# A change to a kernel

A Trainium2 kernel in raw Bass. Each change is traced through the code before it is run; then its result is given, and at the end why.

## The inputs

From the reference program:

~~~python
D_MODEL = 1024
BATCH = 1
SEQ = 256
DEPTH = 2
N_MEM = 256
RMS_EPS = 1e-6
MAX_POS_OFFSET = 1024
MASK_VALUE = -1e30
SSM_GROUPS = 32
SSM_GROUP_CH = 16
SSM_WIDTH = SSM_GROUPS * SSM_GROUP_CH
SSM_STATE = 64
MLA_HEADS = 8
MLA_Q_RANK = 512
MLA_KV_RANK = 256
MLA_NOPE = 64
MLA_ROPE = 32
MLA_V = 64
MLA_WIDTH = MLA_HEADS * MLA_V
ROPE_THETA = 10000.0
Q_BLOCK = 128
HG_HEADS = 4
HG_DK = 128
HG_DV = 128
HG_WIDTH = HG_HEADS * HG_DK
HG_CHUNK = 64
X_HEADS = 4
X_HEAD_DIM = 128
X_WIDTH = X_HEADS * X_HEAD_DIM
D_FF = -(-(8 * D_MODEL) // (3 * 256)) * 256
N_BRANCH = 3
IN_SPLITS = [SSM_WIDTH, MLA_Q_RANK, MLA_KV_RANK, MLA_ROPE,
             HG_HEADS * HG_DK, HG_HEADS * HG_DK, HG_HEADS * HG_DV, HG_HEADS * HG_DV,
             N_BRANCH * D_MODEL]
D_IN = sum(IN_SPLITS)
HEAD_DIM = 64
SWA_Q_HEADS = 8
SWA_KV_HEADS = 2
WINDOW = 128
BLOCK = 128
DIFF_HEADS = 4
DIFF_QK_DIM = 64
DIFF_V_DIM = 2 * DIFF_QK_DIM
D_FF_2 = ((8 * D_MODEL // 3 + 127) // 128) * 128
EPS = 1e-6
def setup_inputs(seed=0):
    out = dict(first_inputs(seed))
    for name, value in second_inputs(seed + 1).items():
        if name != "x":
            out[name + "_2"] = value
    return out
def setup_inputs(seed=0):
    import zlib
    import numpy as np
    out = dict(_drawn_inputs(seed))
    spreads = {}
    factors = {'ssm_lam_re': 8.0,
     'ssm_lam_im': 2.754,
     'ssm_b_re': 3.882,
     'ssm_b_im': 3.739,
     'ssm_c_re': 3.892,
     'ssm_c_im': 3.839,
     'ssm_log_step': 2.934,
     'mla_q_norm': 6.066,
     'norm_cross': 5.526,
     'norm_mem': 2.714,
     'qn_a_2': 8.0,
     'kn_a_2': 8.0,
     'sink_2': 8.0,
     'qn_b_2': 5.236,
     'kn_b_2': 5.571,
     'lk2_2': 3.676,
     'subln_2': 3.592,
     'g_ffn_2': 3.082,
     'conv_b_2': 4.446}
    for name, (base, spread) in spreads.items():
        noise = np.random.default_rng([zlib.crc32(name.encode()), seed]).standard_normal(out[name].shape)
        drawn = base * np.exp(spread * noise) if base else spread * noise
        out[name] = __import__('jax').numpy.asarray(drawn.astype(out[name].dtype))
    for name, factor in factors.items():
        out[name] = (out[name] * factor).astype(out[name].dtype)
    return out
~~~

## The kernel

This version passes the check below. Parts that the changes do not touch are left out, as marked.

~~~python
# ... lines 1 to 3 stand in the diff
from concourse import mybir
ALU = mybir.AluOpType
ACT = mybir.ActivationFunctionType
F32 = mybir.dt.float32
F32R = mybir.dt.float32r
I32 = mybir.dt.int32
U8 = mybir.dt.uint8
AX_X = mybir.AxisListType.X
P = 128
S = 256
TT = S // P
DM = 1024
KT = DM // P
DEPTH = 2
# ... lines 18 to 24 left out
QD = NOPE + ROPE
# ... lines 26 to 28 left out
FT = DFF // P
# ... lines 30 to 32 left out
SWQ, SWKV, DFH = 8, 2, 4
HD = 64
QK_UNITS = [[(0, 8, 0)], [(512, 2, 1), (768, 4, 2)], [(1024, 4, 2), (1280, 4, 3)], [(1536, 4, 3)]]
NU = len(QK_UNITS)
RSLOTS = 4
# ... lines 38 to 40 left out
BANKS = 8
def build(nc, T, out):
# ... lines 43 to 55 stand in the diff
        HG = sb("HG", [P, TT, 512])
        UT = sb("UT", [P, 4, S])
        OT = sb("OT", [P, 8, S])
        PB = sb("PB", [P, 2048])
        W = sb("W", [P, RSLOTS, WCOLS])
        WH = sb("WH", [P, HSLOTS, WCOLS], F32R)
        WL = sb("WL", [P, HSLOTS, WCOLS], F32R)
        IDENT = sb("IDENT", [P, P])
        MASK = sb("MASK", [P, TT, S])
# ... lines 65 to 83 left out
        SINK = sb("SINK", [P, DEPTH, SWQ])
        LAM = sb("LAM", [P, DEPTH, 4])
        SST = sb("SST", [P, 14, 32])
        BT = sb("BT", [P, 4, 2, P])
# ... lines 88 to 96 stand in the diff
        banks = [ctx.enter_context(nc.psum_tensor(f"bank{i}", [P, 512], F32)) for i in range(BANKS)]
        class Sems:
# ... lines 99 to 104 left out
        sem = Sems()
# ... lines 106 to 136 left out
        proj2 = A[:, 0:4608].rearrange("p (t n) -> p t n", t=TT)
        qkT = TB[:, 0:15 * S].rearrange("p (k t) -> p k t", t=S)
# ... lines 139 to 144 stand in the diff
                    for v in (PB[:, 0:512], PB[:, 512:1024], M[:, c:c + 512], M[:, c + 512:c + 1024])]
                   for c in (0, 2048)]
# ... lines 147 to 154 left out
        NR1 = n
        NR2 = 4 * FT
# ... lines 157 to 162 stand in the diff
        R1 = M[:, 0:128]
        R2 = [M[:, 128:256], M[:, 256:384]]
# ... lines 165 to 173 left out
        group = {}
# ... lines 175 to 178 left out
        split_before = {}
# ... lines 180 to 183 left out
        def ahead(name):
            upto = split_before[name]
            while (upto < len(splits) and upto < split_before[name] + AHEAD
                   and splits[upto][0] < chunk_before[name] + RSLOTS):
                upto += 1
            return upto
        def wait_full(eng, name, split_to=None):
# ... lines 191 to 194 left out
        def bank(name):
            return banks[group[name][0]]
        def wait_freed(eng, name):
            b, n = group[name]
            eng.wait_ge(sem[f"bank_free{b}"], n)
# ... lines 200 to 206 stand in the diff
        def p_buf(tag, i):
            return Pm2[i % 4] if tag == "a2" else Pm[i % 4]
        def t_buf(tag, i):
            return PT[(i // 2) % 2] if tag == "a2" and i >= SWQ else PT[i % 2]
# ... lines 211 to 214 left out
        def low_done(m):
            who = splits[m][1]
            return f"low_{who}", sum(1 for _, w in splits[:m + 1] if w == who)
# ... lines 218 to 228 stand in the diff
                    pe.wait_ge(sem[f"bank_free{b}"], use - 1)
                return banks[b]
# ... lines 231 to 236 stand in the diff
            def chunk(name, srcs, k, cols, low="dve"):
# ... lines 238 to 263 left out
            def product(out, a, b, at_a, at_b, start, stop):
                if not isinstance(a, (list, tuple)):
                    return pe.matmul(out, at_a(a), at_b(b), start=start, stop=stop, skip_group_check=True)
                for i, (x, y) in enumerate(((0, 0), (0, 1), (1, 0))):
# ... lines 268 to 274 stand in the diff
                    need_rows(act, k0 + kstep)
# ... lines 276 to 282 left out
                    if k0 + kstep == K:
# ... lines 284 to 289 stand in the diff
            def wide_steps(tag, wname, l, act, K, low="dve"):
# ... lines 291 to 359 left out
            fresh = []
# ... lines 361 to 367 stand in the diff
                ps = begin(tag, "s", m)
                for tt in range(TT):
                    ins = pe.matmul(ps[:, tt * S:tt * S + S], qT[:, tt * P:tt * P + P], kT,
                                    start=(tt == 0), stop=(tt == TT - 1), skip_group_check=True)
                end(ins, tag, "s", m)
            def probs_T(tag, m):
                ps = begin(tag, "t", m)
                for kt in range(TT):
                    for tt in range(TT):
                        ins = pe.transpose(ps[:, kt * S + tt * P:kt * S + tt * P + P],
                                           p_buf(tag, m[1])[:, tt, kt * P:kt * P + P], IDENT[:, :])
                end(ins, tag, "t", m)
# ... lines 380 to 443 left out
            def to_T(tag, src, tiles, wait=None):
# ... lines 445 to 453 left out
            for l in range(DEPTH):
# ... lines 455 to 535 left out
                to_T(("hoT", l), lambda tt, h: HV[:, tt, h * P:h * P + P], 4, wait=(sem["ho_ready"], 2 * (l + 1)))
# ... lines 537 to 554 left out
                for h in range(HEADS + 3):
# ... lines 556 to 559 left out
                    if 2 <= h < HEADS + 2:
                        pe.wait_ge(sem["probs"], probs_at["mla", l, h - 2])
# ... lines 562 to 567 left out
                to_T(("mg", l), lambda tt, k: merged[:, tt, k * P:k * P + P], KT, wait=(sem["merged"], 4 * (l + 1)))
# ... lines 569 to 578 left out
                for h in range(XH + 3):
                    if h < XH:
                        scores("cross", (l, h), cqT[:, h, :], ckT[:, h, :])
                    if 2 <= h < XH + 2:
                        pe.wait_ge(sem["probs"], probs_at["cross", l, h - 2])
# ... lines 584 to 643 left out
            for l in range(DEPTH):
# ... lines 645 to 650 left out
                def qk_T(unit, js):
                    pe.wait_ge(sem["roped2"], NU * l + unit + 1)
                    for j in js:
                        ps = begin("qk2", l, j)
                        for k in range(2):
# ... lines 656 to 729 stand in the diff
                input_from("hT", nrm)
# ... lines 731 to 735 left out
        def low_parts(eng, who, done, upto):
            for m in range(done[0], min(upto, len(splits))):
                n, low = splits[m]
# ... lines 739 to 748 left out
        def _(sp):
            sp.dma_start(X[:, :, :], T["x"][0].rearrange("(t p) n -> p t n", p=P)).then_inc(sem["x_rows"], 16)
            def param(dst, src, **how):
                sp.dma_start(dst, src, **how).then_inc(sem["params"], 16)
# ... lines 753 to 760 left out
            def later(dst, src, **how):
                sp.dma_start(dst, src, **how).then_inc(sem["params_later"], 16)
# ... lines 763 to 786 left out
            for n, (name, srcs, k, cols) in enumerate(chunks):
# ... lines 788 to 799 left out
                for i, src in enumerate(srcs):
                    sp.dma_start(dst[:, :, i * part:(i + 1) * part], src).then_inc(sem[f"w_full{n % RSLOTS}"], 16)
            for tt in range(TT):
                for h in range(2):
                    wait_freed(sp, ("f2d", DEPTH - 1, tt, h))
# ... lines 805 to 807 left out
        def _(pool):
            count = [0]
            def link(ins):
                count[0] += 1
                ins.then_inc(sem["pool_chain"], 1)
                pool.wait_ge(sem["pool_chain"], count[0])
            def signal(ins, name, value):
                ins.then_inc(sem[name], 1)
                pool.wait_ge(sem[name], value)
# ... lines 817 to 851 left out
            def split_to(m):
                low_parts(pool, "pool", lows, m)
# ... lines 854 to 887 left out
            wait_full(pool, ("co", DEPTH - 1, XH - 1))
# ... lines 889 to 895 left out
            signal(pool.affine_select(out=MASK[:, :, :], in_=MASK[:, :, :], compare_op=ALU.is_ge, fill=NEG,
                                    base=128, pattern=[[-P, TT], [1, S]], channel_multiplier=-1), "band", 1)
# ... lines 898 to 907 stand in the diff
                    signal(pool.tensor_tensor(v, v, NHALF[:, 0:2], ALU.pow), "yb_rstd", DFH * l + g + 1)
# ... lines 909 to 912 left out
        def _(act):
            count = [0]
            def link(ins):
                count[0] += 1
                ins.then_inc(sem["act_chain"], 1)
                act.wait_ge(sem["act_chain"], count[0])
            def signal(ins, name, value):
                ins.then_inc(sem[name], 1)
                act.wait_ge(sem[name], value)
            def free_after(ins, *name):
                b, n = group[name]
                ins.then_inc(sem[f"bank_free{b}"], 1)
                act.wait_ge(sem[f"bank_free{b}"], n)
# ... lines 926 to 941 left out
            def full(*name):
                wait_full(act, name, split_to)
# ... lines 944 to 949 left out
            def sums_of(n, version):
                split_to(split_before[(*version, TT - 1, 1)])
                for tt in range(TT):
                    for h in range(2):
                        cols = slice(h * 512, h * 512 + 512)
# ... lines 955 to 957 left out
            def norm_rows(n, src, dst=XN):
                split_to(ahead(("hT", n, 0)) - 1)
# ... lines 960 to 965 stand in the diff
                        full("hT", n, k // 2)
                    signal(copy(HTH[:, k, :], bank(("hT", n, k // 2))[:, (k % 2) * S:(k % 2) * S + S],
                                gain(name, l, k, KT)), "ht_high", next_ht())
            def evict(dst, *name, width=512, func=ACT.Copy, scale=1.0):
                full(*name)
                free_after(act.activation(dst, bank(name)[:, 0:width], func, scale=scale), *name)
# ... lines 972 to 980 stand in the diff
                        link(ins)
                    p = p_buf(tag, i)[:, tt, :]
                    ins = act.activation(p, p, ACT.Exp, bias=NMX[:, i % 4, tt:tt + 1], accum_out=SUM[:, i % 4, tt:tt + 1])
                signal(ins, "exps", map_at[tag, *m])
            def aff_high(tag, l):
                for k in range(FT):
# ... lines 987 to 990 left out
                    else:
                        act.wait_ge(*down_used(tag, l, k - KT))
# ... lines 993 to 995 left out
            def high_of(k, n, *name):
                split_to(max(split_before[name], ahead(name) - 1))
                wait_full(act, name)
                highs_done[0] += 1
                signal(copy(HTH[:, k:k + n, :].rearrange("p a b -> p (a b)"), bank(name)[:, 0:n * S]),
                       "in_high", highs_done[0])
            def take_PT(tag, m, i):
                evict(t_buf(tag, i).rearrange("p a b -> p (a b)"), tag, "t", m)
# ... lines 1004 to 1032 left out
            def setup_rest():
                act.wait_ge(sem["setup_dve"], 2 * DEPTH)
# ... lines 1035 to 1042 left out
            for l in range(DEPTH):
# ... lines 1044 to 1192 left out
                    signal(act.activation(aff[:, f, :], bank(("ff", l, f))[:, 0:S], ACT.Silu),
                           "ffn_gate", FT * l + f + 1)
# ... lines 1195 to 1200 stand in the diff
                else:
                    for tt in range(TT):
                        act.wait_ge(sem["x_final"], tt + 1)
                        ins = act.activation(XN[:, tt, :], X[:, tt, :], ACT.Square, accum_out=SSQ[:, nrm, tt:tt + 1])
                    signal(ins, "ssq", nrm + 1)
# ... lines 1206 to 1212 stand in the diff
                            full("p2", l, j, tt)
                            if NU * l + j >= 2:
                                act.wait_ge(sem["qk_ssq"], NU * l + j - 1)
                            n = 64 * sum(u[1] for u in QK_UNITS[j]) if j == NU - 1 else 512
# ... lines 1217 to 1245 stand in the diff
                nrm += 1
                def conv_silu(f):
                    act.wait_ge(sem["conv_taps"], FT * l + f + 1)
                    signal(act.activation(aff[:, f, :], aff[:, f, :], ACT.Silu), "conv_silu", FT * l + f + 1)
                for f in range(FT):
                    full("f2", l, f)
                    wcol = lambda j: PAR[:, C2 + l * NR2 + j * FT + f:C2 + l * NR2 + j * FT + f + 1]
                    signal(act.activation(aff[:, f, :], bank(("f2", l, f))[:, 0:S], ACT.Identity, scale=wcol(1),
                                          bias=wcol(3)), "conv_mid", FT * l + f + 1)
# ... lines 1255 to 1259 left out
        def _(dve):
            count = [0]
            def link(ins):
                count[0] += 1
                ins.then_inc(sem["dve_chain"], 1)
                dve.wait_ge(sem["dve_chain"], count[0])
            def signal(ins, name, value):
                ins.then_inc(sem[name], 1)
                dve.wait_ge(sem[name], value)
            def free_after(ins, *name):
                b, n = group[name]
                ins.then_inc(sem[f"bank_free{b}"], 1)
                dve.wait_ge(sem[f"bank_free{b}"], n)
            lows = [0]
            def split_to(upto):
                low_parts(dve, "dve", lows, upto)
            def full(*name):
                wait_full(dve, name, split_to)
            tt_ = dve.tensor_tensor
            ts_ = dve.tensor_scalar
            stt = dve.scalar_tensor_tensor
            ht_count = [0]
            def norm_rows(n, src, dst=XN):
# ... lines 1283 to 1288 stand in the diff
                        ht_count[0] += 2
# ... lines 1290 to 1300 left out
            def low_of(k, n, *name):
                lows_done[0] += 1
                part = lambda t: t[:, k:k + n, :].rearrange("p a b -> p (a b)")
                split_to(max(split_before[name], ahead(name) - 1))
                dve.wait_ge(sem["in_high"], lows_done[0])
                free_after(tt_(part(HTL), bank(name)[:, 0:n * S], part(HTH).bitcast(F32), ALU.subtract), *name)
# ... lines 1307 to 1319 left out
                link(tt_(t, t, shape_tmp, ALU.subtract))
# ... lines 1321 to 1326 stand in the diff
                p = p_buf(tag, i)
# ... lines 1328 to 1331 left out
                nm = NMX[:, i % 4, :]
                if sink is None:
                    signal(dve.tensor_reduce(nm, p, AX_X, ALU.max, negate=True), "row_max", map_at[tag, *m])
# ... lines 1335 to 1337 left out
            def normalize(tag, m, i):
                dve.wait_ge(sem["exps"], map_at[tag, *m])
                link(dve.reciprocal(SUM[:, i % 4, :], SUM[:, i % 4, :]))
                for tt in range(TT):
                    ins = ts_(p_buf(tag, i)[:, tt, :], p_buf(tag, i)[:, tt, :], SUM[:, i % 4, tt:tt + 1], None, ALU.mult)
                    if tt == 0:
                        link(ins)
                signal(ins, "probs", probs_at[tag, *m])
# ... lines 1346 to 1673 left out
            dve.wait_ge(sem["band"], 1)
# ... lines 1675 to 1680 stand in the diff
                nrm += 1
                for c, (trig, half) in enumerate(((0, 0), (0, 1), (1, 0), (1, 1))):
                    for kind in range(4):
# ... lines 1684 to 1690 stand in the diff
                    signal(dve.tensor_reduce(ssq.rearrange("p (t h) -> p t h", t=TT),
                                             sq2[u % 2][:, :, 0:nh * HD].rearrange("p t (h d) -> p t h d", d=HD),
# ... lines 1693 to 1698 stand in the diff
                        v = proj2[:, :, c0:c0 + n * HD].rearrange("p t (h d) -> p t h d", d=HD)
                        h0 = (c0 - 512 * u) // HD
# ... lines 1701 to 1706 stand in the diff
                                          .broadcast_to([P, TT, n, 32]) for c in range(4)]
# ... lines 1708 to 1716 left out
                        if n == 2:
# ... lines 1718 to 1762 stand in the diff
                nrm += 1
# ... lines 1764 to 1792 left out
~~~

## The check

Each version is built for the chip and then run in the instruction-level simulator with its race detector on. The run must end, and the outputs must be finite and agree with the reference within bounds. A version can fail by a data race, a semaphore race, a deadlock, NaN or inf, wrong values, a read of memory that it has not written, or a refusal by the build. The simulator fills memory that was never written with NaN and refuses most reads of bytes that still belong to an earlier tile.

## Change 1, to the kernel above

~~~diff
--- before.py
+++ after.py
@@ -1,3 +1,4 @@
+import itertools
 from contextlib import ExitStack
 import numpy as np
 import concourse.bass as bass
@@ -43,13 +44,16 @@
     with ExitStack() as ctx:
         def sb(name, shape, dt=F32):
             return ctx.enter_context(nc.sbuf_tensor(name, shape, dt))
+        m_at, _ = nc.bump_sbuf(5760 * 4)
         X = sb("X", [P, TT, DM])
         XN = sb("XN", [P, TT, DM])
         HTH = sb("HTH", [P, KT, S], F32R)
         HTL = sb("HTL", [P, KT, S], F32R)
         A = sb("A", [P, 6144])
         TB = sb("TB", [P, 8192])
-        M = sb("M", [P, 5760])
+        M = nc.alloc_sbuf_tensor_at("M", [P, 5760], F32, offset=m_at)
+        BANDR = nc.alloc_sbuf_tensor_at("BANDR", [P, TT, P], F32R, offset=m_at + 5120 * 4)
+        IDENTR = nc.alloc_sbuf_tensor_at("IDENTR", [P, P], F32R, offset=m_at + (5120 + TT * P) * 4)
         HQ = sb("HQ", [P, HGH, S])
         HK = sb("HK", [P, HGH, S])
         HV = sb("HV", [P, TT, 512])
@@ -88,9 +92,10 @@
         CT = sb("CT", [P, 2, PAIRS, 32])
         QKG = BT[:, 0:2, :, :].rearrange("p a b n -> p (a b n)").rearrange("p (l c d) -> p l c d", l=DEPTH, c=4)
         SUBLN = BT[:, 2, :, :]
-        NMX = sb("NMX", [P, 4, TT])
-        SUM = sb("SUM", [P, 4, TT])
-        SINKE = sb("SINKE", [P, 4, TT])
+        NMX = sb("NMX", [P, 16, TT])
+        SUM = sb("SUM", [P, 16, TT])
+        SINKE = sb("SINKE", [P, SWQ, TT])
+        NSINK = sb("NSINK", [P, DEPTH, SWQ])
         SMALL = sb("SMALL", [P, 64])
         SCR = sb("SCR", [P, 256])
         YSSQ = sb("YSSQ", [P, DFH, TT])
@@ -139,6 +144,8 @@
         sq2 = [TB[:, 4096 + 1024 * i:5120 + 1024 * i].rearrange("p (t n) -> p t n", t=TT) for i in range(2)]
         ro2 = [TB[:, 6144 + 512 * i:6656 + 512 * i].rearrange("p (t h d) -> p t h d", t=TT, d=32) for i in range(2)]
         GR = TB[:, 7168:8192].rearrange("p (c k t d) -> p c k t d", c=4, k=4, t=TT)
+        HT2 = M[:, 3072:5120].rearrange("p (k t) -> p k t", t=S)
+        yat = proj2[:, :, 0:512]
         kdup = M[:, 0:512].rearrange("p (t h d) -> p t h d", t=TT, d=P)
         ybt = M[:, 512:1536].rearrange("p (t n) -> p t n", t=TT)
         Pm, Pm2 = [[v.rearrange("p (t s) -> p t s", t=TT)
@@ -157,6 +164,7 @@
         C2 = NR1
         C3 = C2 + DEPTH * NR2
         CLS = C3 + 4 * PAIRS
+        whole = {"g_attn_2": HT2}
         def gain(name, l, k, per):
             c = at_row[name] + l * per + k
             return PAR[:, c:c + 1]
@@ -200,7 +208,7 @@
         all_maps = [(tag, l, h) for l in range(DEPTH) for tag, n in (("mla", HEADS), ("cross", XH)) for h in range(n)]
         all_maps += [("a2", l, i) for l in range(DEPTH) for i in range(SWQ + 2 * DFH)]
         map_at = {m: n + 1 for n, m in enumerate(all_maps)}
-        with_probs = [m for m in all_maps if m[0] != "a2" or m[2] < SWQ or m[2] % 2 == 1]
+        with_probs = [m for m in all_maps if m[0] != "a2" or m[2] >= SWQ and m[2] % 2 == 1]
         probs_at = {m: n + 1 for n, m in enumerate(with_probs)}
         FINAL = 4 * DEPTH
         xn_at = lambda n: n + 1 if n < FINAL else n
@@ -218,11 +226,16 @@
         @block.tensor
         def _(pe):
             done = {"n": 0}
+            uses = {}
+            unfinished = set()
             open_at = {}
             def begin(*name):
-                n = done["n"]
+                while done["n"] % BANKS in unfinished:
+                    done["n"] += 1
+                b = done["n"] % BANKS
                 done["n"] += 1
-                b, use = n % BANKS, n // BANKS + 1
+                use = uses[b] = uses.get(b, 0) + 1
+                unfinished.add(b)
                 assert name not in group, name
                 group[name] = (b, use)
                 if use > 1:
@@ -231,6 +244,7 @@
             def end(ins, *name):
                 split_before[name] = len(splits)
                 chunk_before[name] = len(chunks)
+                unfinished.discard(group[name][0])
                 ins.then_inc(sem[f"bank_full{group[name][0]}"], 1)
             def freed(*name):
                 wait_freed(pe, name)
@@ -268,7 +282,10 @@
                     m = pe.matmul(out, at_a(a[x]), at_b(b[y]), start=(start and i == 0), stop=(stop and i == 2),
                                   skip_group_check=True)
                 return m
-            def token_out(tag, wname, l, act, K, c0, cols, low="dve", kstep=2):
+            def token_out(*args, **how):
+                for _ in token_steps(*args, **how):
+                    pass
+            def token_steps(tag, wname, l, act, K, c0, cols, low="dve", kstep=2):
                 ps = [begin(*tag, tt) for tt in range(TT)]
                 for k0 in range(0, K, kstep):
                     n, w = chunk(tag, rows(wname, l, k0, kstep, c0, cols), kstep, cols, low)
@@ -284,6 +301,7 @@
                         release_with(n, (*tag, TT - 1))
                     else:
                         release(n, m)
+                    yield
             def token_out_wide(*args, **how):
                 for _ in wide_steps(*args, **how):
                     pass
@@ -361,7 +379,7 @@
             def input_from(*tag, per=2, tiles=KT):
                 fresh[:] = [((*tag, j), per * j) for j in range(tiles // per)]
             def need_rows(act, k):
-                while act is HT and fresh and k > fresh[0][1]:
+                while any(act is t for t in (HT, *whole.values())) and fresh and k > fresh[0][1]:
                     freed(*fresh.pop(0)[0])
             HT = (HTH, HTL)
             def scores(tag, m, qT, kT):
@@ -656,74 +674,120 @@
                             for tt in range(TT):
                                 m = pe.transpose(ps[:, k * S + tt * P:k * S + tt * P + P], srcs[2 * j + k](tt), IDENT[:, :])
                         end(m, "qk2", l, j)
-                for j in range(5):
-                    token_out(("p2", l, j), "w_in_2", l, HT, KT, 512 * j, 512 if j < 4 else 256, low="pool")
-                    if j == 2:
+                def proj(j, kstep=2):
+                    return token_steps(("p2", l, j), "w_in_2", l, HT2, KT, 512 * j, 512 if j < 4 else 256, low=None,
+                                       kstep=kstep)
+                def window_scores(h):
+                    r = 64 * (h % 2)
+                    ps = begin("a2", "s", (l, h))
+                    for tt in range(TT):
+                        pe.matmul(ps[:, tt * S:tt * S + S], qkT[r:r + 64, h // 2, tt * P:tt * P + P],
+                                  qkT[r:r + 64, 4 + h // 4, :], start=(tt == 0), stop=False, skip_group_check=True)
+                    for tt in range(TT):
+                        c = tt * S + (1 - tt) * P
+                        m = pe.matmul(ps[:, c:c + P], IDENTR[:, :], BANDR[:, tt, :], start=False, stop=(tt == TT - 1),
+                                      skip_group_check=True)
+                    end(m, "a2", "s", (l, h))
+                def window_probs(h):
+                    freed("a2", "s", (l, h))
+                    probs_T("a2", (l, h))
+                def window_out(h):
+                    freed("a2", "t", (l, h))
+                    for tt in range(TT):
+                        if h == 0:
+                            begin("so", l, tt)
+                        ps = bank(("so", l, tt))
+                        for kt in range(TT):
+                            m = pe.matmul(ps[:, h * HD:h * HD + HD], t_buf("a2", h)[:, kt, tt * P:tt * P + P],
+                                          proj2[:, kt, 640 + (h // 4) * HD:640 + (h // 4) * HD + HD],
+                                          start=(h == 0 and kt == 0), stop=(h == SWQ - 1 and kt == TT - 1),
+                                          skip_group_check=True)
+                        if h == SWQ - 1:
+                            end(m, "so", l, tt)
+                def diff_scores(h):
+                    r = 64 * (h % 2)
+                    scores("a2", (l, SWQ + h), qkT[r:r + 64, 6 + h // 2, :], qkT[r:r + 64, 10 + h // 2, :])
+                def diff_probs(g):
+                    i = SWQ + 2 * g + 1
+                    pe.wait_ge(sem["probs"], probs_at["a2", l, i])
+                    probs_T("a2", (l, i))
+                def diff_out(g):
+                    i = SWQ + 2 * g + 1
+                    pt = t_buf("a2", i)
+                    freed("a2", "t", (l, i))
+                    ps = begin("do", l, g)
+                    for tt in range(TT):
+                        for kt in range(TT):
+                            m = pe.matmul(ps[:, tt * P:tt * P + P], pt[:, kt, tt * P:tt * P + P],
+                                          proj2[:, kt, 1792 + g * P:1792 + g * P + P],
+                                          start=(tt == 0 and kt == 0), stop=(tt == 1 and kt == 1),
+                                          skip_group_check=True)
+                    end(m, "do", l, g)
+                def out_T(tag, src, j):
+                    ps = begin(tag, l, j)
+                    for k in range(2):
+                        for tt in range(TT):
+                            m = pe.transpose(ps[:, k * S + tt * P:k * S + tt * P + P],
+                                             src[:, tt, (2 * j + k) * P:(2 * j + k) * P + P], IDENT[:, :])
+                    end(m, tag, l, j)
+                for j in range(3):
+                    for _ in proj(j):
+                        pass
+                    if j == 1:
                         qk_T(0, (0, 1))
-                    if j == 3:
-                        qk_T(1, (2, 3))
-                maps = [("sw", h) for h in range(SWQ)] + [("df", h) for h in range(2 * DFH)]
-                for i in range(len(maps) + 3):
-                    if i == 0:
-                        for j in range(3):
-                            freed("qk2", l, j)
-                    if i == 2:
-                        qk_T(2, (4, 5))
-                    if i == 4:
-                        qk_T(3, (6,))
-                    if i == SWQ:
-                        for j in range(3, 7):
-                            freed("qk2", l, j)
-                    if i < len(maps):
-                        kind, h = maps[i]
-                        r = 64 * (h % 2)
-                        if kind == "sw":
-                            scores("a2", (l, i), qkT[r:r + 64, h // 2, :], qkT[r:r + 64, 4 + h // 4, :])
-                        else:
-                            scores("a2", (l, i), qkT[r:r + 64, 6 + h // 2, :], qkT[r:r + 64, 10 + h // 2, :])
-                    if 2 <= i < len(maps) + 2:
-                        kind, h = maps[i - 2]
-                        if kind == "sw" or h % 2 == 1:
-                            pe.wait_ge(sem["probs"], probs_at["a2", l, i - 2])
-                            probs_T("a2", (l, i - 2))
-                    if i >= 3:
-                        kind, h = maps[i - 3]
-                        pt = t_buf("a2", i - 3)
-                        if kind == "sw":
-                            freed("a2", "t", (l, i - 3))
-                            if h % 2 == 0:
-                                begin("so", l, h // 2)
-                            ps = bank(("so", l, h // 2))
-                            for kt in range(TT):
-                                m = pe.matmul(ps[64 * (h % 2):64 * (h % 2) + 64, 0:S],
-                                              proj2[:, kt, 640 + (h // 4) * HD:640 + (h // 4) * HD + HD],
-                                              pt[:, kt, :], start=(kt == 0), stop=(kt == 1), skip_group_check=True)
-                            if h % 2 == 1:
-                                end(m, "so", l, h // 2)
-                        elif h % 2 == 1:
-                            freed("a2", "t", (l, i - 3))
-                            g = h // 2
-                            ps = begin("do", l, g)
-                            for tt in range(TT):
-                                for kt in range(TT):
-                                    m = pe.matmul(ps[:, tt * P:tt * P + P], pt[:, kt, tt * P:tt * P + P],
-                                                  proj2[:, kt, 1792 + g * P:1792 + g * P + P],
-                                                  start=(tt == 0 and kt == 0), stop=(tt == 1 and kt == 1),
-                                                  skip_group_check=True)
-                            end(m, "do", l, g)
-                    if i == len(maps):
-                        for g in range(SWQ // 2):
-                            freed("so", l, g)
-                        mix = wide_steps(("wo2", l), "w_out_2", l, HT, 8, low="pool")
-                        next(mix)
-                        next(mix)
-                    if i > len(maps):
-                        next(mix)
+                qk_T(1, (2, 3))
+                for j in range(3):
+                    freed("qk2", l, j)
+                pe.wait_ge(sem["band_high"], 1)
+                rest = itertools.chain(proj(3), proj(4, kstep=4))
+                for h in range(SWQ):
+                    window_scores(h)
+                    next(rest, None)
+                    if h >= 1:
+                        window_probs(h - 1)
+                    if h >= 2:
+                        window_out(h - 2)
+                qk_T(2, (4, 5))
+                window_probs(SWQ - 1)
+                window_out(SWQ - 2)
+                qk_T(3, (6,))
+                for j in range(3, 7):
+                    freed("qk2", l, j)
+                diff_scores(0)
+                diff_scores(1)
+                for tt in range(TT):
+                    freed("p2", l, 4, tt)
+                window_out(SWQ - 1)
+                diff_scores(2)
+                diff_scores(3)
+                for tt in range(TT):
+                    freed("so", l, tt)
+                for j in range(2):
+                    out_T("yaT", yat, j)
+                diff_probs(0)
+                mix = wide_steps(("wo2", l), "w_out_2", l, HT, 8, low="pool")
                 for g in range(DFH):
-                    freed("do", l, g)
-                to_T(("ybT", l), lambda tt, k: ybt[:, tt, k * P:k * P + P], 4)
-                for j in range(2):
-                    freed("ybT", l, j)
+                    if g < 2:
+                        diff_scores(2 * g + 4)
+                        diff_scores(2 * g + 5)
+                    if g == 0:
+                        for j in range(2):
+                            freed("yaT", l, j)
+                    next(mix)
+                    if g == DFH - 1:
+                        for i in range(2):
+                            freed("do", l, i)
+                        out_T("ybT", ybt, 0)
+                    diff_out(g)
+                    if g < DFH - 1:
+                        diff_probs(g + 1)
+                freed("ybT", l, 0)
+                next(mix)
+                next(mix)
+                for i in range(2, DFH):
+                    freed("do", l, i)
+                out_T("ybT", ybt, 1)
+                freed("ybT", l, 1)
                 for _ in mix:
                     pass
                 norm_T(nrm)
@@ -898,10 +962,8 @@
             for l in range(DEPTH):
                 norm_rstd(nrm, halves=l > 0)
                 nrm += 1
-                split_to(ahead(("p2", l, 4, 1)))
                 for g in range(DFH):
-                    if g == DFH - 1:
-                        split_to(split_before["do", l, g] + 1)
+                    split_to(ahead(("do", l, g)))
                     pool.wait_ge(sem["yb_sq"], DFH * l + g + 1)
                     v = YSSQ[:, g, :]
                     link(pool.tensor_scalar(v, v, 1.0 / P, EPS, ALU.mult, ALU.add))
@@ -960,6 +1022,15 @@
                 act.wait_ge(sem["rstd"], n + 1)
                 signal(copy(dst[:, 0, :], src[:, 0, :], RSTD[:, n, 0:1]), "xn_act", xn_at(n))
             def norm_cols(n, name, l):
+                if name in whole:
+                    dst = whole[name]
+                    split_to(ahead(("hT", n, 0)))
+                    for j in range(0, KT // 2, 2):
+                        full("hT", n, j)
+                        ps = bank(("hT", n, j))
+                        link(copy(dst[:, 2 * j, :], ps[:, 0:S], gain(name, l, 2 * j, KT)))
+                        free_after(copy(dst[:, 2 * j + 1, :], ps[:, S:2 * S], gain(name, l, 2 * j + 1, KT)), "hT", n, j)
+                    return
                 split_to(ahead(("hT", n, 0)))
                 for k in range(KT):
                     if k % 2 == 0:
@@ -972,9 +1043,17 @@
             two = lambda buf, j: buf[:, 2 * j:2 * j + 2, :].rearrange("p a b -> p (a b)")
             def exps(tag, m, i):
                 act.wait_ge(sem["row_max"], map_at[tag, *m])
-                if tag == "a2" and i < SWQ:
-                    signal(act.activation(SINKE[:, i % 4, :], NMX[:, i % 4, :], ACT.Exp, bias=SINK[:, m[0], i:i + 1]),
-                           "sink_exp", SWQ * m[0] + i + 1)
+                if tag == "a2":
+                    if i < SWQ:
+                        link(act.activation(SINKE[:, i, :], NMX[:, i, :], ACT.Exp, bias=SINK[:, m[0], i:i + 1]))
+                    ps = bank((tag, "s", m))
+                    for tt in range(TT):
+                        ins = act.activation(p_buf(tag, i)[:, tt, :], ps[:, tt * S:tt * S + S], ACT.Exp,
+                                             bias=NMX[:, i, tt:tt + 1], accum_out=SUM[:, i, tt:tt + 1])
+                        if tt < TT - 1:
+                            link(ins)
+                    free_after(ins, tag, "s", m)
+                    return
                 ins = None
                 for tt in range(TT):
                     if ins is not None:
@@ -1195,6 +1274,11 @@
                 aff_high("ff", l)
             sums_of(nrm, ("ffd", DEPTH - 1))
             nrm += 1
+            act.wait_ge(sem["band"], 1)
+            link(copy(IDENTR[:, :], IDENT[:, :]))
+            for tt in range(TT):
+                ins = copy(BANDR[:, tt, :], MASK[:, tt, (1 - tt) * P:(2 - tt) * P])
+            signal(ins, "band_high", 1)
             for l in range(DEPTH):
                 if l:
                     sums_of(nrm, ("f2d", l - 1))
@@ -1206,7 +1290,7 @@
                 norm_rows(nrm, X)
                 norm_cols(nrm, "g_attn_2", l)
                 nrm += 1
-                for j in range(5):
+                def take_proj(j):
                     for tt in range(TT):
                         width = 512 if j < 4 else 256
                         if j < NU:
@@ -1217,29 +1301,53 @@
                             signal(act.activation(sq2[j % 2][:, tt, 0:n], bank(("p2", l, j, tt))[:, 0:n], ACT.Square),
                                    "qk_sq", 2 * (NU * l + j) + tt + 1)
                         evict(proj2[:, tt, 512 * j:512 * j + width], "p2", l, j, tt, width=width)
-                    for t in {2: (0, 1), 3: (2, 3)}.get(j, ()):
-                        evict(two(qkT, t), "qk2", l, t)
-                n_maps = SWQ + 2 * DFH
-                for i in range(n_maps + 3):
-                    for t in {2: (4, 5), 4: (6,)}.get(i, ()):
-                        evict(two(qkT, t), "qk2", l, t)
-                    if i < n_maps:
+                def take_qk(*js):
+                    for j in js:
+                        evict(two(qkT, j), "qk2", l, j)
+                def out_squares(g):
+                    full("do", l, g)
+                    ps = bank(("do", l, g))
+                    link(act.activation(SCR[:, 0:P], ps[:, 0:P], ACT.Square, accum_out=YSSQ[:, g, 0:1]))
+                    signal(act.activation(SCR[:, 0:P], ps[:, P:2 * P], ACT.Square, accum_out=YSSQ[:, g, 1:2]),
+                           "yb_sq", DFH * l + g + 1)
+                def diff_exps(g):
+                    for i in (SWQ + 2 * g, SWQ + 2 * g + 1):
                         exps("a2", (l, i), i)
-                    if 2 <= i < n_maps + 2 and (i - 2 < SWQ or i % 2 == 1):
-                        take_PT("a2", (l, i - 2), i - 2)
-                    if i >= 4 and i % 2 == 0 and i - 3 < SWQ:
-                        high_of((i - 4) // 2, 1, "so", l, (i - 4) // 2)
-                    if i >= 3 and i - 3 >= SWQ and i % 2 == 0:
-                        g = (i - 3 - SWQ) // 2
-                        full("do", l, g)
-                        ps = bank(("do", l, g))
-                        link(act.activation(SCR[:, 0:P], ps[:, 0:P], ACT.Square,
-                                            accum_out=YSSQ[:, g, 0:1]))
-                        signal(act.activation(SCR[:, 0:P], ps[:, P:2 * P], ACT.Square,
-                                              accum_out=YSSQ[:, g, 1:2]),
-                               "yb_sq", DFH * l + g + 1)
+                def take_diff(g):
+                    i = SWQ + 2 * g + 1
+                    take_PT("a2", (l, i), i)
+                take_proj(0)
+                take_proj(1)
+                take_qk(0, 1)
+                take_proj(2)
+                take_qk(2, 3)
+                for h in range(SWQ):
+                    exps("a2", (l, h), h)
+                    if h == 3:
+                        take_proj(3)
+                    if h == 5:
+                        take_proj(4)
+                    if h >= 1:
+                        take_PT("a2", (l, h - 1), h - 1)
+                take_qk(4, 5)
+                take_PT("a2", (l, SWQ - 1), SWQ - 1)
+                take_qk(6)
+                diff_exps(0)
+                diff_exps(1)
                 for j in range(2):
-                    high_of(4 + 2 * j, 2, "ybT", l, j)
+                    high_of(2 * j, 2, "yaT", l, j)
+                take_diff(0)
+                diff_exps(2)
+                out_squares(0)
+                take_diff(1)
+                diff_exps(3)
+                out_squares(1)
+                take_diff(2)
+                out_squares(2)
+                take_diff(3)
+                high_of(4, 2, "ybT", l, 0)
+                out_squares(3)
+                high_of(6, 2, "ybT", l, 1)
                 sums_of(nrm, ("wo2", l))
                 norm_rows(nrm, X)
                 norm_cols(nrm, "g_ffn_2", l)
@@ -1283,6 +1391,16 @@
                 dve.wait_ge(sem["rstd"], n + 1)
                 signal(ts_(dst[:, 1, :], src[:, 1, :], RSTD[:, n, 1:2], None, ALU.mult), "xn_dve", xn_at(n))
             def norm_cols(n, name, l):
+                if name in whole:
+                    dst = whole[name]
+                    split_to(ahead(("hT", n, 0)))
+                    for j in range(1, KT // 2, 2):
+                        full("hT", n, j)
+                        ps = bank(("hT", n, j))
+                        link(ts_(dst[:, 2 * j, :], ps[:, 0:S], gain(name, l, 2 * j, KT), None, ALU.mult))
+                        free_after(ts_(dst[:, 2 * j + 1, :], ps[:, S:2 * S], gain(name, l, 2 * j + 1, KT), None, ALU.mult),
+                                   "hT", n, j)
+                    return
                 split_to(ahead(("hT", n, 0)))
                 for k in range(KT):
                     if k % 2 == 0:
@@ -1321,6 +1439,14 @@
             def row_max(tag, m, i, scale, mask, sink=None):
                 full(tag, "s", m)
                 ps = bank((tag, "s", m))[:, :].rearrange("p (t s) -> p t s", t=TT)
+                if tag == "a2":
+                    nm = NMX[:, i, :]
+                    ins = dve.tensor_reduce(nm, ps, AX_X, ALU.max, negate=True)
+                    if sink is not None:
+                        link(ins)
+                        ins = ts_(nm, nm, sink, None, ALU.min)
+                    signal(ins, "row_max", map_at[tag, *m])
+                    return
                 before = (tag, "t", (m[0], i - 4))
                 if before in group:
                     full(*before)
@@ -1675,6 +1801,9 @@
             dve.wait_ge(sem["gains2"], 16 * 5)
             for l in range(DEPTH):
                 link(ts_(SUBLN[:, l, :], SUBLN[:, l, :], 1.0 - LINIT[l], None, ALU.mult))
+                for kind in (0, 2):
+                    link(ts_(QKG[:, l, kind, :], QKG[:, l, kind, :], HD ** -0.5, None, ALU.mult))
+            link(ts_(NSINK[:, :, :], SINK[:, :, :], -1.0, None, ALU.mult))
             for l in range(DEPTH):
                 norm_rows(nrm, X)
                 norm_cols(nrm, "g_attn_2", l)
@@ -1684,7 +1813,8 @@
                         ins = tt_(GR[:, c, kind, :, :], RC2[:, :, trig, :],
                                   QKG[:, l, kind:kind + 1, 32 * half:32 * half + 32].broadcast_to([P, TT, 32]), ALU.mult)
                 link(ins)
-                for u, parts in enumerate(QK_UNITS):
+                def norm_rope(u):
+                    parts = QK_UNITS[u]
                     nh = 8 if u < NU - 1 else sum(x[1] for x in parts)
                     ssq, rstd = HSSQ[:, u % 2, 0:TT * nh], HRSTD[:, u % 2, 0:TT * nh]
                     dve.wait_ge(sem["qk_sq"], 2 * (NU * l + u + 1))
@@ -1693,6 +1823,7 @@
                                              AX_X, ALU.add), "qk_ssq", NU * l + u + 1)
                     link(ts_(ssq, ssq, 1.0 / HD, EPS, ALU.mult, ALU.add))
                     link(rsqrt(rstd, ssq, SMALL[:, 32:32 + TT * nh], SMALL[:, 48:48 + TT * nh].bitcast(I32)))
+                    yield
                     for tt in range(TT):
                         wait_freed(dve, ("p2", l, u, tt))
                     for c0, n, kind in parts:
@@ -1701,6 +1832,7 @@
                         r = rstd.rearrange("p (t h o) -> p t h o", t=TT, o=1)[:, :, h0:h0 + n, :]
                         link(tt_(v, v, r.broadcast_to([P, TT, n, HD]), ALU.mult))
                     for c0, n, kind in parts:
+                        yield
                         v = proj2[:, :, c0:c0 + n * HD].rearrange("p t (h d) -> p t h d", d=HD)
                         x1, x2 = v[:, :, :, 0:32], v[:, :, :, 32:64]
                         c1, c2, s1, s2 = [GR[:, c, kind, :, :].rearrange("p t (o d) -> p t o d", o=1)
@@ -1718,45 +1850,71 @@
                             for c in range(2):
                                 link(dve.tensor_copy(kdup[:, :, :, c * HD:c * HD + HD], v))
                     signal(ins, "roped2", NU * l + u + 1)
-                n_maps = SWQ + 2 * DFH
-                for i in range(n_maps + 4):
-                    if i < n_maps:
-                        sw = i < SWQ
-                        row_max("a2", (l, i), i, HD ** -0.5, MASK[:, :, :] if sw else None,
-                                sink=SINK[:, l, i:i + 1] if sw else None)
-                    if 1 <= i < n_maps + 1:
-                        j = i - 1
-                        if j < SWQ:
-                            dve.wait_ge(sem["sink_exp"], SWQ * l + j + 1)
-                            dve.wait_ge(sem["exps"], map_at["a2", l, j])
-                            link(tt_(SUM[:, j % 4, :], SUM[:, j % 4, :], SINKE[:, j % 4, :], ALU.add))
-                            normalize("a2", (l, j), j)
-                        elif j % 2 == 1:
-                            dve.wait_ge(sem["exps"], map_at["a2", l, j])
-                            link(dve.reciprocal(SUM[:, j % 4, :], SUM[:, j % 4, :]))
-                            link(dve.reciprocal(SUM[:, (j - 1) % 4, :], SUM[:, (j - 1) % 4, :]))
-                            link(ts_(SUM[:, j % 4, :], SUM[:, j % 4, :], LAM[:, l, 2:3], None, ALU.mult))
-                            for tt in range(TT):
-                                link(ts_(Pm2[j % 4][:, tt, :], Pm2[j % 4][:, tt, :], SUM[:, j % 4, tt:tt + 1], None, ALU.mult))
-                                ins = stt(Pm2[j % 4][:, tt, :], Pm2[(j - 1) % 4][:, tt, :], SUM[:, (j - 1) % 4, tt:tt + 1],
-                                          Pm2[j % 4][:, tt, :], ALU.mult, ALU.add)
-                                if tt == 0:
-                                    link(ins)
-                            signal(ins, "probs", probs_at["a2", l, j])
-                    if i >= 5 and i % 2 == 1 and i - 5 < SWQ:
-                        low_of((i - 5) // 2, 1, "so", l, (i - 5) // 2)
-                    if i - 4 >= SWQ and (i - 4) % 2 == 1:
-                        g = (i - 4 - SWQ) // 2
-                        dve.wait_ge(sem["yb_rstd"], DFH * l + g + 1)
-                        ps = bank(("do", l, g))
-                        for tt in range(TT):
-                            ins = stt(ybt[:, tt, g * P:g * P + P], ps[:, tt * P:tt * P + P], YSSQ[:, g, tt:tt + 1],
-                                      SUBLN[:, l, :], ALU.mult, ALU.mult)
-                            if tt == 0:
-                                link(ins)
-                        free_after(ins, "do", l, g)
+                def max_of(i):
+                    row_max("a2", (l, i), i, 1.0, None, sink=NSINK[:, l, i:i + 1] if i < SWQ else None)
+                def window_norm():
+                    for h in range(SWQ):
+                        wait_freed(dve, ("a2", "s", (l, h)))
+                    link(tt_(SUM[:, 0:SWQ, :], SUM[:, 0:SWQ, :], SINKE[:, :, :], ALU.add))
+                    link(dve.reciprocal(SUM[:, 0:SWQ, :], SUM[:, 0:SWQ, :]))
+                    for tt in range(TT):
+                        full("so", l, tt)
+                        r = SUM[:, 0:SWQ, tt:tt + 1].broadcast_to([P, SWQ, HD])
+                        free_after(tt_(yat[:, tt, :].rearrange("p (h d) -> p h d", d=HD),
+                                       bank(("so", l, tt))[:, :].rearrange("p (h d) -> p h d", d=HD), r, ALU.mult),
+                                   "so", l, tt)
+                def diff_mix(g):
+                    i = SWQ + 2 * g
+                    for j in (i, i + 1):
+                        wait_freed(dve, ("a2", "s", (l, j)))
+                    link(dve.reciprocal(SUM[:, i:i + 2, :], SUM[:, i:i + 2, :]))
+                    link(ts_(SUM[:, i + 1, :], SUM[:, i + 1, :], LAM[:, l, 2:3], None, ALU.mult))
+                    p1, p2 = p_buf("a2", i), p_buf("a2", i + 1)
+                    for tt in range(TT):
+                        link(ts_(p2[:, tt, :], p2[:, tt, :], SUM[:, i + 1, tt:tt + 1], None, ALU.mult))
+                        ins = stt(p2[:, tt, :], p1[:, tt, :], SUM[:, i, tt:tt + 1], p2[:, tt, :], ALU.mult, ALU.add)
+                        if tt == 0:
+                            link(ins)
+                    signal(ins, "probs", probs_at["a2", l, i + 1])
+                def diff_norm(g):
+                    dve.wait_ge(sem["yb_rstd"], DFH * l + g + 1)
+                    ps = bank(("do", l, g))
+                    for tt in range(TT):
+                        ins = stt(ybt[:, tt, g * P:g * P + P], ps[:, tt * P:tt * P + P], YSSQ[:, g, tt:tt + 1],
+                                  SUBLN[:, l, :], ALU.mult, ALU.mult)
+                        if tt == 0:
+                            link(ins)
+                    free_after(ins, "do", l, g)
+                for u in range(2):
+                    for _ in norm_rope(u):
+                        pass
+                rest = itertools.chain(norm_rope(2), norm_rope(3))
+                for h in range(SWQ):
+                    max_of(h)
+                    next(rest, None)
+                for _ in rest:
+                    pass
+                max_of(SWQ)
+                max_of(SWQ + 1)
+                window_norm()
+                max_of(SWQ + 2)
+                max_of(SWQ + 3)
+                diff_mix(0)
                 for j in range(2):
-                    low_of(4 + 2 * j, 2, "ybT", l, j)
+                    low_of(2 * j, 2, "yaT", l, j)
+                max_of(SWQ + 4)
+                max_of(SWQ + 5)
+                diff_mix(1)
+                max_of(SWQ + 6)
+                max_of(SWQ + 7)
+                diff_norm(0)
+                diff_mix(2)
+                diff_norm(1)
+                diff_mix(3)
+                low_of(4, 2, "ybT", l, 0)
+                diff_norm(2)
+                diff_norm(3)
+                low_of(6, 2, "ybT", l, 1)
                 add_x("wo2", l)
                 norm_rows(nrm, X)
                 norm_cols(nrm, "g_ffn_2", l)
~~~

### Trace

1. Hunks in order:
- `itertools` import.
- `M` is placed by `bump_sbuf`. `BANDR` (columns 5120-5375) and `IDENTR` (5376-5503) alias its tail.
- `NMX`/`SUM` grow to 16 rows, `SINKE` becomes 8 rows, `NSINK` is new.
- `HT2` is `M[3072:5120]`; `yat` is `proj2[:, :, 0:512]`; `whole` is new.
- `with_probs` keeps only odd diff maps.
- `begin` skips unfinished banks and counts uses per bank.
- `token_steps` becomes a generator; `need_rows` knows `HT2`.
- PE second-half attention is rewritten. Pool splits move.
- ACT: `norm_cols`, `exps`, band copies and attention order. DVE: `norm_cols`, `row_max`, scaled q gains, `norm_rope` generator and the matching order.

2. Addresses. In the second half `M` holds `kdup` 0-511, `ybt` 512-1535, `Pm2` 2048-3071, `HT2` 3072-5119, `BANDR`/`IDENTR` 5120-5503. The end, 5504, is below 5760, and the printed views are disjoint. `BANDR` is written once but read in both layers; does anything overwrite it between? The place of `aff` and the FFN scratch is left out, so this cannot be decided. Growth is 96 + 96 + 32 + 64 = 288 bytes per partition; the total cannot be formed.

3. `HT2`. ACT fills tiles of banks j = 0 and 2, DVE j = 1 and 3; each bank gets one `free_after`, and the first copy has a `link`. PE pops `fresh` because `act is t` holds for `HT2`, so reads follow `freed`. Thresholds 0, 2, 4, 6 are all passed in `proj(0)`, so `fresh` is empty later. `HT2` is no tuple, so `product` takes its single-matmul branch. `chunk` with `low=None` is left out. Both engines skip the `ht_high` counters together.

4. Band. ACT waits `band`, copies, signals `band_high`; PE waits `band_high`. The first `BANDR` copy has no link, but ACT is a strict FIFO with the increment on the later copy, as in the final sums loop. In `window_scores` only the first matmul has `start`. The Trainium skill's page on PSUM says this clears the whole bank's bits, so tt=1 overwrites clear columns, and the band matmuls then add at columns 128-255 (tt=0) and 256-383 (tt=1). Diagonal blocks get no mask. Is that right? The printed select keeps s >= q-128, zero effect on diagonals; the other select is in left-out lines, and the inclusive 128 fits a symmetric window. Not decidable further.

5. Softmax. q gains of kinds 0 and 2 get 1/8, and k kinds 1 and 3 do not. `nm = min(-max, -sink)` equals the negated max with sink, and `SINKE = exp(nm + sink)`. Window normalisation moves to `window_norm`: (SUM + SINKE) reciprocal times `so`. SUM order: DVE waits `wait_freed` on all eight score banks, which ACT frees after its linked first half. `NSINK` is written with a link before use; `SINK` is read sooner than before, but no parameter wait is printed between the two places.

6. `row_max` drops `full(*before)`. Can `exps(h)` overwrite a P buffer still being transposed? At h = 4, ACT has already done `take_PT(2)`, which waited for the t bank of map 2, later than map 0. For map 8 it has done `take_PT(7)`. Maps 12 and 13 follow `take_diff(0)`, whose transpose waited for `probs`, signalled after `diff_mix(0)` read both buffers. Maps 14 and 15 follow `take_diff(1)`. Closed by the ACT order.

7. PT buffers. `take_PT(h-1)` overwrites the buffer of `window_out(h-3)`. PE issues that before `probs_T(h-1)`, and the skill says matmuls complete in program order, so the full bank covers it. For diff, g=2 reuses PT[0] of `diff_out(0)`, issued before `diff_probs(2)`.

8. Banks, taking `p2 0` at 0,1: p2 1 at 2,3; qk2 0,1 at 4,5; p2 2 at 6,7; qk2 2,3 at 0,1. Window: s0 2, proj3 3,4 (open), s1 5, t0 6, s2 7, t1 0, so 1,2 (open), s3 5, t2 6, s4 7, proj4 0 and 3. Bank 3 needs `take_proj(3)`, which ACT does after `exps(3)`, whose scores are already issued. Then t3 4, s5 5, t4 6, s6 7, t5 0 (needs `take_proj(4)`, at h=5), s7 3, t6 4, qk2 4,5 at 5,6, t7 7, qk2 6 at 0. Every previous user is freed by earlier ACT work, without a cycle.

9. Diff banks: s8 3, s9 4, s10 5, s11 6, yaT 7,0, t9 1, s12 2, s13 3, mix 4-7 (assuming all four begin at once), do0 0, t11 1, s14 2, s15 3. do1 returns to 0 and needs `diff_norm(0)`; DVE reaches it after `max_of` 14 and 15, whose scores PE issued earlier in g=1, and Pool gives rstd from `out_squares(0)`. t13 1, do2 2, t15 3, ybT0 0 after `freed("do", l, 1)`, do3 1, ybT1 2. No cycle.

10. Generators. `proj(3)` takes four steps at h=0..3, `proj(4, kstep=4)` two at h=4,5; chunk size 4×256 equals 2×512. DVE `rest`: h=3 ends unit 2 and waits unit 3's squares, after `max_of(3)` is signalled, so ACT can reach `take_proj(3)`. Unit 3 finishes at h=5.

11. Mix. Four `next` use k=0..3 after both `yaT` are freed, two more after `ybT` 0, matching the old pace. ACT splits through `out_squares` or `high_of` and Pool through `ahead(("do", l, g))` before waiting `yb_sq`; neither waits on a mix step that needs its own later split. The inside of `wide_steps` and the split code is left out.

12. Values read: V at 640-767 is covered by `roped2` of unit 1, which waited for both evictions; V at 1792-2303 by `roped2` of unit 3 and `freed("p2", l, 4, tt)`. `so` starts clear the bank once, at h=0, kt=0; other heads overwrite fresh columns and accumulate at kt=1. `high_of`/`low_of` orders agree: yaT 0, 1, ybT 0, 1.

13. The riskiest new access is ACT writing P buffers without `before`; it is closed by the `take_PT` order. What remains open is hidden: the use of `M` past 5120, the first mask, and the allocator calls. No printed line fails, so the forecast is a pass.

Verdict before the run: it passes the check (chance of passing: 76 in 100).

### Result

The version passed the check. It also gave the right result on a Trainium2 chip.

## Why change 1 passed

A near version deadlocked:

~~~text
DeadlockException: Deadlock detected!
simulate(): machine quiescent with 7 timeline(s) still parked — deadlock:
  Core 0: DVE waits for an instruction of its own.
  Core 0: DVE is stuck at I-20741 (EventSemaphore, just before kernel.py:1424): probs (Sem139) is 25 and must be >= 33. DVE I-20765 (TensorScalarPtr, kernel.py:1875) would add 1, but comes 14 instructions after this wait, on the same engine; 6 more instructions would add to it.
[cut]
~~~

From that version to this one:

~~~diff
--- before.py
+++ after.py
@@ -209,5 +209,5 @@
         all_maps += [("a2", l, i) for l in range(DEPTH) for i in range(SWQ + 2 * DFH)]
         map_at = {m: n + 1 for n, m in enumerate(all_maps)}
-        with_probs = [m for m in all_maps if m[0] != "a2" or m[2] < SWQ or m[2] % 2 == 1]
+        with_probs = [m for m in all_maps if m[0] != "a2" or m[2] >= SWQ and m[2] % 2 == 1]
         probs_at = {m: n + 1 for n, m in enumerate(with_probs)}
         FINAL = 4 * DEPTH
~~~

The riskiest count is `probs`. `signal` increments and then makes its own engine wait for the value, so that value must equal the number of increments made so far.

The change deletes the window maps' `normalize` call; window normalisation moves to `window_norm`, which signals no `probs`. In the second half only `diff_mix` increments it, once per odd diff map. The new condition `m[2] >= SWQ and m[2] % 2 == 1` counts exactly those.

With 8 MLA and 4 cross maps in each of two layers, 24 entries come first. The first odd diff map (8 + 1) is therefore entry 25, and `diff_mix(0)` raises the count to 25.

The near version still listed window maps through `m[2] < SWQ`. Eight entries that nobody signals took 25 to 32, so the same map got 33. The message shows this: `probs` is 25 and "must be >= 33", with DVE waiting "for an instruction of its own". The next increment, I-20765, stands after the wait on the same queue. One reached, one next and six more make the eight odd diff maps of two layers.

PE's wait in `diff_probs` uses the same table. The rule comes from the code; the message confirms it.

The trace in hindsight. The forecast was right. Step 13 decided it, on the P buffers; step 6's order for them holds. The `probs` count, on which the near version died, is only listed in step 1 and never run: 24 earlier entries, then 25 for map 9. Step 1's "keeps only odd diff maps" holds for the `a2` maps alone, since the MLA and cross maps stay listed.

Step 11 is false in "matching the old pace": the old code made four `next(mix)` calls and no more until both `ybT` banks were freed, whereas the new code makes two further calls between the two `ybT` transposes.

The bank numbers of steps 8 and 9 and the generator counts of step 10 recount correctly. Step 8's closing "freed by earlier ACT work" is too wide: `norm_cols` on DVE frees the `hT` banks of j = 1 and 3. That adds no cycle, since `proj(0)` already waits for them.

Steps 2, 4 and 11 rested partly on left-out lines. The pass and the right result on the chip settle the doubts over `M` past 5120, the first mask and the allocator for this input.

To carry over. When a change removes the producer of a counted signal for some items, recount the table that turns items into wait values, and check that every listed item up to the last one waited for still has exactly one increment, including where the signalling engine waits on its own count.
